# A change to a kernel

A Trainium2 kernel in raw Bass. Each change is traced through the code before it is run; then its result is given, and at the end why.

## The inputs

From the reference program:

~~~python
D_MODEL = 1024
BATCH = 1
SEQ = 512
DEPTH = 2
DEC_BATCH = 8
DEC_SEQ = 8
PAST_LEN = 2048
PAGE_SIZE = 128
N_MIXERS = 2
HEAD_DIM = 64
MIX_W = D_MODEL
MEM_HEADS = 4
MEM_W = MEM_HEADS * HEAD_DIM
N_MEM = 256
FOX_W = MIX_W - MEM_W
FOX_HEADS = FOX_W // HEAD_DIM
CONV_CH = MIX_W - MEM_W
CONV_WIDTH = 31
D_FF = ((8 * D_MODEL + 3 * 256 - 1) // (3 * 256)) * 256
Q_BLOCK = 128
N_CONV_LAYERS = (DEPTH + 1) // 2
N_FOX_LAYERS = DEPTH // 2
FORGET_BIAS_MIN = 3.0
FORGET_BIAS_MAX = 12.0
EPS = 1e-6
NEG_INF = -1e30
kernel_name = 'hybrid_conformer_conv_fox_memory_decoder_step'
~~~

The reference program's inputs, by name, type and shape:

~~~text
x_prompt: float32 [1, 512, 1024]
x_sample: float32 [8, 8, 1024]
cache_conv: float32 [1, 8, 30, 768]
cache_fox_k: float32 [1, 160, 128, 12, 64]
cache_fox_v: float32 [1, 160, 128, 12, 64]
cache_fox_logf: float32 [1, 160, 128, 12]
cache_mem_k: float32 [2, 8, 256, 4, 64]
cache_mem_v: float32 [2, 8, 256, 4, 64]
page_table: int32 [8, 16]
mem_prompt: float32 [1, 256, 1024]
norm1: float32 [2, 1024]
conv_w_in: float32 [1, 1024, 1792]
conv_dw: float32 [1, 31, 768]
conv_dw_b: float32 [1, 768]
conv_ln_g: float32 [1, 768]
conv_ln_b: float32 [1, 768]
fox_w_in: float32 [1, 1024, 2572]
fox_b_f: float32 [1, 12]
fox_q_norm: float32 [1, 64]
fox_k_norm: float32 [1, 64]
mem_norm: float32 [2, 1024]
w_mem_kv: float32 [2, 1024, 512]
mem_q_norm: float32 [2, 64]
mem_k_norm: float32 [2, 64]
w_out: float32 [2, 1024, 1024]
norm2: float32 [2, 1024]
w_gate_up: float32 [2, 1024, 5632]
w_down: float32 [2, 2816, 1024]
~~~

## The kernel

This version passes the check below. Parts that the changes do not touch are left out, as marked.

~~~python
from contextlib import ExitStack
import concourse.bass as bass
from concourse import mybir
ALU = mybir.AluOpType
ACT = mybir.ActivationFunctionType
F32 = mybir.dt.float32
F32R = mybir.dt.float32r
I32 = mybir.dt.int32
AX_X = mybir.AxisListType.X
P = 128
EPS = 1e-6
NEG = -1e30
# ... lines 13 to 26 left out
def build(nc, x_prompt, x_sample, cache_conv, cache_fox_k, cache_fox_v, cache_fox_logf,
# ... lines 28 to 32 left out
    SEQ, D = x_prompt.shape[1:]
    NB, NQ = x_sample.shape[:2]
    NS = NB * NQ
    T = SEQ + NS
    HT = T // 2
    KD = D // P
    TT = SEQ // P
    W = conv_dw.shape[1]
    H = W - 1
    CH = conv_dw.shape[2]
    KC = CH // P
    DF = w_down.shape[1]
    KF = DF // P
    KF2 = KF // 2
# ... lines 47 to 50 left out
    MH = cache_mem_k.shape[3]
    NM = mem_prompt.shape[1]
    MT = NM // P
    MW = MH * DH
    MP = MH // 2
    GS = 4
    GR = NB // GS
    ROWS = NH * NQ
    QR = 4 * NQ
# ... lines 60 to 70 left out
    N_MEM = 4
    C_WO0 = C_MEM0 + N_MEM
# ... lines 73 to 89 left out
    MEM_UNITS = [("mem", hp, t, NM) for hp in range(MP) for t in range(TT)]
    FOX_UNITS = [("fox", hp, t, (t + 1) * P) for hp in range(HP) for t in range(TT)]
    with ExitStack() as ctx:
        def sem(name):
            return ctx.enter_context(nc.semaphore(name))
# ... lines 95 to 106 left out
        aH = sb("aH", [P, KD, T], F32R)
        aL = sb("aL", [P, KD, T], F32R)
# ... lines 109 to 112 left out
        sq = sb("sq", [P, 2, T])
        tmp = sb("tmp", [P, 2, T])
        rb = sb("rb", [P, T])
        ident = sb("ident", [P, P])
        ones = sb("ones", [P, P])
        blocks = sb("blocks", [P, P])
        after = sb("after", [P, P])
        V_N1, V_N2, V_MEM = 0, 2 * KD, 4 * KD
        V_DWB, V_LNG, V_LNB = 6 * KD, 6 * KD + KC, 6 * KD + 2 * KC
        V_MQ = 6 * KD + 3 * KC
        N_VEC = V_MQ + 4
        vec = sb("vec", [P, N_VEC])
        dw_at = top[0]
        dw = sb("dw", [P, KC, W])
        eps = sb("eps", [P, 3])
# ... lines 128 to 162 left out
        yc, o = at("yc", [P, KC, T], o)
        mb0, _, o0 = memory_buffers(0, o, None, None)
# ... lines 165 to 210 left out
        S, o = at("S", [ROWS, NPAST + NS], o)
# ... lines 212 to 220 left out
        for c in range(RING):
            if c == RING - 1:
                buffer, ring_end = at(f"vring{c}", [P, CPG, CH], ring_end)
            else:
                buffer, o = at(f"vring{c}", [P, CPG, CH], o)
            vring.append(buffer)
        assert ring_end <= ring_at + 4 * 6 * LARGE
        os_, o = at("os_", [ROWS, 4 * DH], o)
        L1_END = o
        ystage, _ = at("ystage", [P, 2, D], BASE)
        MBS = (mb0, mb1)
# ... lines 232 to 237 stand in the diff
        raw_in = [sem(f"raw_in{s}") for s in range(2)]
        ks_in, vs_in = sem("ks_in"), sem("vs_in")
        k_in = [sem(f"k_in{s}") for s in range(RING)]
        v_in = [sem(f"v_in{s}") for s in range(RING)]
        lf_in = sem("lf_in")
        hi_done, lo_done, w_used, acc_ready, acc_free = (sem(n) for n in ("hi_done", "lo_done", "w_used", "acc_ready", "acc_free"))
        consts = sem("consts")
        consts1 = sem("consts1")
        vchain = sem("vchain")
        diag_ready, taps_ready, y_begun = sem("diag_ready"), sem("taps_ready"), sem("y_begun")
        ysq_used, swish_done, usc_done = sem("ysq_used"), sem("swish_done"), sem("usc_done")
        x_new, sq_done, sq_used, ss_ready = (sem(n) for n in ("x_new", "sq_done", "sq_used", "ss_ready"))
        sq_added = sem("sq_added")
# ... lines 251 to 257 stand in the diff
        at_s, at_max, at_exp, at_prob, at_pv, at_hi, at_lo = (sem(n) for n in ("at_s", "at_max", "at_exp", "at_prob", "at_pv", "at_hi", "at_lo"))
        qd_done, oT_ready, oT_hi = sem("qd_done"), sem("oT_ready"), sem("oT_hi")
        silu_done, g_done, gH_done, gL_done = (sem(n) for n in ("silu_done", "g_done", "gH_done", "gL_done"))
        e_done, zab_done, c_ready, c_done, stage_done = (sem(n) for n in ("e_done", "zab_done", "c_ready", "c_done", "stage_done"))
        qx_done, lftot_done, rx_done = (sem(n) for n in ("qx_done", "lftot_done", "rx_done"))
        kt_ready, kt_ev_v, kt_ev_a, kt_used = (sem(n) for n in ("kt_ready", "kt_ev_v", "kt_ev_a", "kt_used"))
        sc_ready, sc_free, sn_ready, sn_free = (sem(n) for n in ("sc_ready", "sc_free", "sn_ready", "sn_free"))
        smax_done, sexp_done, pt_ready, pt_free, o_ready, o_done = (sem(n) for n in ("smax_done", "sexp_done", "pt_ready", "pt_free", "o_ready", "o_done"))
        k_used, v_used = sem("k_used"), sem("v_used")
        stored = sem("stored")
        k_stored = [sem(f"k_stored{s}") for s in range(2)]
        y_stored = [sem(f"y_stored{s}") for s in range(2)]
# ... lines 270 to 274 left out
        def _(dve):
            steps = Steps(vchain)
            tr = [0]
            def link(instruction):
                steps.inc(instruction)
                dve.wait_ge(vchain, steps.value())
            def lo(n0, i=0):
                s, size = n0 % 2, chunk_size(n0)
                dve.wait_ge(hi_done, n0 + 1 + 2 * i)
                nc.vector.tensor_tensor(wL[s][:, 0:size], raw[:, s, 0:size], wH[s][:, 0:size].bitcast(F32),
                                        ALU.subtract).then_inc(lo_done, 1)
# ... lines 286 to 290 left out
            def norm(r):
# ... lines 292 to 294 left out
                for k in range(KD + 1):
                    if k < KD:
                        if KD * r + k >= 2:
                            dve.wait_ge(a_ready, KD * r + k - 1)
                        nc.vector.scalar_tensor_tensor(out=tmp[:, k % 2], in0=xT[:, k], scalar=vec[:, gain + k:gain + k + 1],
                                                       in1=rb[:], op0=ALU.mult, op1=ALU.mult).then_inc(v_done, 1)
# ... lines 301 to 304 left out
            def finish_head(z0, out, gain, h0, i=0):
                dve.wait_ge(head_root, h0 + 1 + 2 * i)
                link(nc.vector.reciprocal(rb[:], rb[:]))
                nc.vector.scalar_tensor_tensor(out=out, in0=tmp[:, z0 % 2], scalar=vec[:, gain:gain + 1], in1=rb[:],
                                               op0=ALU.mult, op1=ALU.mult).then_inc(hn_done, 1)
# ... lines 310 to 316 left out
            def memory_split(l, g):
# ... lines 318 to 328 left out
                nc.vector.tensor_tensor(mb["mL"][:, 2 * g:2 * g + 2, :].rearrange("p k n -> p (k n)"), mb["stage"][:, g % 2, :],
                                        mb["mH"][:, 2 * g:2 * g + 2, :].rearrange("p k n -> p (k n)").bitcast(F32),
                                        ALU.subtract).then_inc(mL_done, 1)
# ... lines 332 to 336 left out
            def memory_kv(l):
                mb = MBS[l]
                dve.wait_ge(kvsq_done, l + 1)
                (nc.vector.tensor_reduce(stat[:, 36:36 + MT * MH].rearrange("p (t h) -> p t h", t=MT),
                                             sq[:, :, 0:MW].rearrange("p t (h d) -> p t h d", h=MH), AX_X, ALU.add)).then_inc(kss_done, 1)
                dve.wait_ge(k_root, l + 1)
                link(nc.vector.reciprocal(stat[:, 44:44 + MT * MH], stat[:, 44:44 + MT * MH]))
                for t in range(MT):
                    link(nc.vector.tensor_tensor(mb["km"][:, t].rearrange("p (h d) -> p h d", h=MH),
                                                 ps[:, t, 0:MW].rearrange("p (h d) -> p h d", h=MH),
                                                 stat[:, 44 + MH * t:44 + MH * t + MH].unsqueeze(2).broadcast_to([P, MH, DH]), ALU.mult))
                    last = nc.vector.tensor_tensor(mb["km"][:, t].rearrange("p (h d) -> p h d", h=MH),
                                                   mb["km"][:, t].rearrange("p (h d) -> p h d", h=MH),
                                                   gk_row[:, l:l + 1, :].broadcast_to([P, MH, DH]), ALU.mult)
                last.then_inc(kv_done, 1)
                bank = group()
# ... lines 353 to 372 stand in the diff
                    dve.wait_ge(at_hi, h0 + i + 1)
                    nc.vector.tensor_tensor(aL[:, tile, t * P:(t + 1) * P], ps[:, 4 + u % 2, 0:P],
                                            aH[:, tile, t * P:(t + 1) * P].bitcast(F32), ALU.subtract).then_inc(at_lo, 1)
# ... lines 376 to 384 left out
                def scale(i):
                    u, keys = u0 + i, units[i][3]
                    st = stat[:, 8 * (u % 2):8 * (u % 2) + 8]
                    dve.wait_ge(at_exp, u + 1)
                    link(nc.vector.reciprocal(st[:, 4:6], st[:, 2:4]))
                    for e in range(2):
                        last = nc.vector.tensor_scalar(mb["prob"][:, u % 2, e, 0:keys], mb["prob"][:, u % 2, e, 0:keys],
                                                       st[:, 4 + e:5 + e], None, ALU.mult)
                    last.then_inc(at_prob, 1)
                scale(0)
                for i, (kind, hp, t, keys) in enumerate(units):
                    u = u0 + i
                    if kind == "mem":
# ... lines 398 to 400 left out
                    else:
                        for e in range(2):
# ... lines 403 to 416 stand in the diff
                    u = u0 + G
                    st = stat[:, 8 * (u % 2):8 * (u % 2) + 8]
                    if G:
                        dve.wait_ge(at_s, u)
                    for hp in range(MP):
                        for e in range(2):
                            r = slice(DH * e, DH * e + DH)
                            col = (2 * hp + e) * NQ
                            src = mb["qm"][r, hp, SEQ + G * GS * NQ:SEQ + (G + 1) * GS * NQ].rearrange("p (b q) -> p b q", b=GS)
                            last = nc.vector.tensor_copy(mb["qd"][r, :, hp, col:col + NQ], src)
                    last.then_inc(qd_done, 1)
                    for b in range(GS):
# ... lines 429 to 436 stand in the diff
                                            ALU.mult).then_inc(at_prob, 1)
                    bank = group()
                    nc.vector.tensor_copy(mb["pT"][:, 0, 0:MT, :].rearrange("p k q -> p (k q)"), bank[:, 0:MT * P]).then_inc(tr_free, 1)
                    dve.wait_ge(at_pv, u + 1)
                    nc.vector.tensor_copy(mb["o"][:], ps[:, 4 + u % 2, 0:MW]).then_inc(at_lo, 1)
                    marks["sample memory", l, G] = tr[0]
                    bank = group()
                    dve.wait_ge(oT_hi, GR * l + G + 1)
                    for s in range(MP):
                        for e in range(2):
                            r = slice(DH * e, DH * e + DH)
                            src = bank[r, s * P:(s + 1) * P].rearrange("p (b h q) -> p b h q", b=GS, h=MH)[:, :, 2 * s + e, :]
                            to = slice(SEQ + G * GS * NQ, SEQ + (G + 1) * GS * NQ)
                            last = nc.vector.tensor_tensor(aL[r, KC + s, to].rearrange("p (b q) -> p b q", b=GS), src,
                                                           aH[r, KC + s, to].rearrange("p (b q) -> p b q", b=GS).bitcast(F32), ALU.subtract)
                    last.then_inc(tr_free, 1)
            def residual(c0, per_tile, r):
                if r < 4:
                    link(nc.vector.memset(rb[:], 0.0))
                added = (KD - 1) * (r - 1)
                def tile(j0, i):
                    for s in range(per_tile):
                        n0 = c0 + per_tile * j0 + s + 1
                        if n0 < C_END:
                            lo(n0, i if per_tile == 1 else 2 * i)
                    dve.wait_ge(w_used, c0 + per_tile * (j0 + 1) + 2 * per_tile * i)
                    x = xT[:, bass.ds(j0 + 2 * i, 1), :].rearrange("p o (a n) -> p (o a) n", a=2)
                    nc.vector.tensor_tensor(x, x, acc(j0 % 2), ALU.add).then_inc(x_new, 1)
                    if r < 4 and j0:
                        dve.wait_ge(sq_done, KD * r + j0 + 2 * i)
                        if j0 > 1:
                            dve.wait_ge(sq_added, added + j0 - 1 + 2 * i)
                        nc.vector.tensor_tensor(rb[:], rb[:], sq[:, (j0 - 1) % 2], ALU.add).then_inc(sq_added, 1)
                for j in range(2):
                    tile(j, 0)
                with dve.Fori(0, KD // 2 - 2) as i:
                    for j in range(2, 4):
                        tile(j, i)
                for j in range(KD - 2, KD):
                    tile(j, 0)
            def ffn(l):
                c0, g0 = C_GU[l], l * KF
                def tile(f0, i):
                    lo(c0 + 2 * f0 + 1, 2 * i)
                    lo(c0 + 2 * f0 + 2, 2 * i)
                    dve.wait_ge(silu_done, g0 + f0 + 1 + 2 * i)
                    dve.wait_ge(w_used, c0 + 2 * f0 + 2 + 4 * i)
                    if g0 + f0 >= 2:
                        dve.wait_ge(gL_done, g0 + f0 - 1 + 2 * i)
                    nc.vector.tensor_tensor(halves(tmp[:, f0 % 2]), acc(2 * (f0 % 2) + 1), halves(sq[:, f0 % 2]),
                                            ALU.mult).then_inc(g_done, 1)
                    dve.wait_ge(gH_done, g0 + f0 + 1 + 2 * i)
                    f = bass.ds(f0 + 2 * i, 1)
                    nc.vector.tensor_tensor(gL[:, f, :].rearrange("p o n -> p (o n)"), tmp[:, f0 % 2],
                                            gH[:, f, :].rearrange("p o n -> p (o n)").bitcast(F32), ALU.subtract).then_inc(gL_done, 1)
# ... lines 492 to 538 left out
            def taps(c0, i, first, end):
# ... lines 540 to 545 left out
                for j in range(first, end):
# ... lines 547 to 558 left out
                    else:
                        last.then_inc(y_done, 1)
            MIDDLE = (PE_TAPS + W) // 2
            def conv_tile(c0, i=0):
                glu(c0, i)
                lo(C_CONV + 2 * c0 + 3, 2 * i)
                if c0 >= 2:
                    taps(c0 - 2, i, PE_TAPS, MIDDLE)
                lo(C_CONV + 2 * c0 + 4, 2 * i)
                if c0 >= 2:
                    taps(c0 - 2, i, MIDDLE, W)
# ... lines 570 to 598 left out
                    taps(KC - 1, 0, 2 * PE_TAPS + third * (i - 1), 2 * PE_TAPS + third * i if i < 3 else W)
            taps(KC - 2, 0, 2 * PE_TAPS, 2 * PE_TAPS + 3)
            dve.wait_ge(taps_ready, KC)
# ... lines 602 to 623 stand in the diff
            residual(C_DN0, 2, 2)
            norm(2)
            dve.wait_ge(consts1, CONSTS1)
            link(nc.vector.memset(work[:, 0], 0.0))
            link(nc.vector.memset(lfd[:], 0.0))
            link(nc.vector.memset(qx[:], 0.0))
            Z = MP
            lo(C_FOX + 1)
            lo(C_FOX + 2)
            dve.wait_ge(hn_ready, Z + 1)
            nc.vector.tensor_copy(work[:, 0, 0:TT * NH], ps[:, 4, 0:TT * NH])
            nc.vector.tensor_copy(work[0:NS, 0, TT * NH:], ps[0:NS, 4, TT * NH:(TT + 1) * NH]).then_inc(hn_done, 1)
            dve.wait_ge(hn_done, Z + 1)
            nc.vector.scalar_tensor_tensor(out=work[:, 1], in0=work[:, 0], scalar=-1.0, in1=work[:, 0],
                                           op0=ALU.mult, op1=ALU.max).then_inc(zab_done, 1)
# ... lines 639 to 735 left out
            def output(b):
                dve.wait_ge(oT_hi, GR * 2 + 1 + b)
                for s in range(2):
                    for e in range(2):
# ... lines 740 to 742 left out
                        src = ps[r, 6, s * ROWS:(s + 1) * ROWS].rearrange("p (j c) -> p j c", c=QR)[:, :, col:col + NQ]
# ... lines 744 to 796 left out
        def _(act):
# ... lines 798 to 803 left out
            def square(r, j0, i=0):
                act.wait_ge(x_new, KD * (r - 1) + j0 + 1 + 2 * i)
                if j0 >= 2:
                    act.wait_ge(sq_added, (KD - 1) * (r - 1) + j0 - 1 + 2 * i)
                x = xT[:, bass.ds(j0 + 2 * i, 1), :].rearrange("p o n -> p (o n)")
                nc.scalar.activation(sq[:, j0 % 2], x, ACT.Square).then_inc(sq_done, 1)
            def norm(r):
                act.wait_ge(ss_ready, r + 1)
                nc.scalar.activation(halves(rb[:]), ps[:, 4:6, 0:HT], ACT.Sqrt, bias=eps[:, 0:1]).then_inc(norm_root, 1)
                for k in range(KD):
                    act.wait_ge(v_done, KD * r + k + 1)
                    nc.scalar.activation(aH[:, k], tmp[:, k % 2], ACT.Copy).then_inc(vH_done, 1)
            def head_tile(z0, i=0):
# ... lines 817 to 821 left out
                nc.scalar.activation(halves(sq[:, z0 % 2]), acc(z0 % 2), ACT.Square).then_inc(z_done, 1)
            def head_norm(z0, i=0):
# ... lines 824 to 826 left out
                nc.scalar.activation(halves(rb[:]), ps[:, 4:6, 0:HT], ACT.Sqrt, bias=eps[:, 1:2]).then_inc(head_root, 1)
            def memory_rows(l):
                mb = MBS[l]
                act.wait_ge(mem_in, 16 * (l + 1))
                for t in range(MT):
                    nc.scalar.activation(mb["stage"][:].rearrange("p s n -> p (s n)"), mb["mem"][:, t],
                                         ACT.Square, accum_out=stat[:, 32 + t:33 + t]).then_inc(ms_done, 1)
                    act.wait_ge(ms_done, MT * l + t + 1)
                nc.scalar.activation(stat[:, 34:34 + MT], stat[:, 32:32 + MT], ACT.Sqrt, bias=eps[:, 0:1]).then_inc(mem_root, 1)
# ... lines 836 to 840 left out
            def memory_kv(l):
# ... lines 842 to 844 left out
                nc.scalar.activation(sq[:, :, 0:MW], ps[:, 0:MT, 0:MW], ACT.Square).then_inc(kvsq_done, 1)
                act.wait_ge(kss_done, l + 1)
                nc.scalar.activation(stat[:, 44:44 + MT * MH], stat[:, 36:36 + MT * MH], ACT.Sqrt, bias=eps[:, 1:2]).then_inc(k_root, 1)
            def exps(u, unit, mb):
                kind, hp, t, keys = unit
# ... lines 850 to 860 stand in the diff
                    u = u0 + i
                    if i + 2 < len(units):
                        exps(u + 2, units[i + 2], mb)
# ... lines 864 to 876 stand in the diff
                    bank = ps[:, 6 + g % 2, :]
                    for s in range(MP):
                        for e in range(2):
                            r = slice(DH * e, DH * e + DH)
                            src = bank[r, s * P:(s + 1) * P].rearrange("p (b h q) -> p b h q", b=GS, h=MH)[:, :, 2 * s + e, :]
                            to = slice(SEQ + G * GS * NQ, SEQ + (G + 1) * GS * NQ)
                            last = nc.scalar.activation(aH[r, KC + s, to].rearrange("p (b q) -> p b q", b=GS), src, ACT.Copy)
                    last.then_inc(oT_hi, 1)
            def residual(c0, per_tile, r):
                def tile(j0, i):
                    for s in range(per_tile):
                        n0 = c0 + per_tile * j0 + s + 1
                        if n0 < C_END:
                            hi(n0, i if per_tile == 1 else 2 * i)
                    if r < 4:
                        square(r, j0, i)
                for j in range(2):
                    tile(j, 0)
                with act.Fori(0, KD // 2 - 2) as i:
                    for j in range(2, 4):
                        tile(j, i)
                for j in range(KD - 2, KD):
                    tile(j, 0)
            def ffn(l):
                c0, g0 = C_GU[l], l * KF
                def tile(f0, i):
                    hi(c0 + 2 * f0 + 1, 2 * i)
                    hi(c0 + 2 * f0 + 2, 2 * i)
                    if g0 + f0 >= 2:
                        act.wait_ge(g_done, g0 + f0 - 1 + 2 * i)
                    nc.scalar.activation(halves(sq[:, f0 % 2]), acc(2 * (f0 % 2)), ACT.Silu).then_inc(silu_done, 1)
                    act.wait_ge(g_done, g0 + f0 + 1 + 2 * i)
                    f = bass.ds(f0 + 2 * i, 1)
                    nc.scalar.activation(gH[:, f, :].rearrange("p o n -> p (o n)"), tmp[:, f0 % 2], ACT.Copy).then_inc(gH_done, 1)
# ... lines 911 to 939 left out
            for j in range(KD):
# ... lines 941 to 943 left out
                nc.scalar.activation(sq[:, j % 2], xT[:, j], ACT.Square).then_inc(sq_done, 1)
            norm(0)
            def y_begin(c0, i=0):
                c = c0 + 2 * i
                act.wait_ge(taps_ready, c0 + 1 + 2 * i)
                bias = vec[:, bass.ds(V_DWB + c0 + 2 * i, 1)]
                y = yc[:, bass.ds(c, 1), :].rearrange("p o n -> p (o n)")
                nc.scalar.activation(y[:, 0:SEQ], ps[:, 4 * (c0 % 2), 0:SEQ], ACT.Identity, bias=bias)
                nc.scalar.activation(y[:, SEQ:T], ps[:, 4 * (c0 % 2) + 1, 0:NS], ACT.Identity, bias=bias).then_inc(y_begun, 1)
            def gate(c0, i=0):
# ... lines 954 to 956 left out
                nc.scalar.activation(halves(sq[:, c0 % 2]), acc(2 * (c0 % 2) + 1), ACT.Sigmoid).then_inc(sig_done, 1)
# ... lines 958 to 983 left out
            last.then_inc(usc_done, 1)
            head_norm(1)
# ... lines 986 to 1000 stand in the diff
                act.wait_ge(swish_done, c + 1)
                nc.scalar.activation(aH[:, c], yc[:, c], ACT.Copy).then_inc(mixf_done, 1)
            residual(C_WO0, 1, 1)
            norm(1)
            ffn(0)
            residual(C_DN0, 2, 2)
            norm(2)
            Z = MP
            hi(C_FOX + 1)
            act.wait_ge(w_used, C_FOX + 1)
            nc.scalar.activation(tmp[0:NH, Z % 2, :].rearrange("p (a n) -> p a n", a=2), acc(Z % 2)[0:NH], ACT.Identity,
                                 bias=bf[:, 0:1]).then_inc(z_done, 1)
# ... lines 1013 to 1015 left out
            nc.scalar.activation(work[:, 1], work[:, 1], ACT.Exp, scale=-1.0).then_inc(e_done, 1)
# ... lines 1017 to 1049 left out
            def output(b):
                act.wait_ge(oT_ready, b + 1)
                for s in range(2):
                    for e in range(2):
# ... lines 1054 to 1056 left out
                        src = ps[r, 6, s * ROWS:(s + 1) * ROWS].rearrange("p (j c) -> p j c", c=QR)[:, :, col:col + NQ]
# ... lines 1058 to 1084 left out
        def _(pe):
            tr = [0]
            def transposes(jobs):
# ... lines 1088 to 1092 left out
                for src in jobs:
# ... lines 1094 to 1096 left out
                    last = nc.tensor.transpose(ps[0:m, 6 + g % 2, col:col + n], src, ident[0:n, 0:n])
                    col += n
                last.then_inc(tr_ready, 1)
                return g
            def product(n0, i, slot, H_, L_, k0, ks, first, last, ready=None):
                s = n0 % 2
# ... lines 1103 to 1109 stand in the diff
                            for h in range(2):
                                mm = nc.tensor.matmul(ps[:, 2 * slot + h, 0:HT], weights[:, w], a[:, k0 + k, h * HT:(h + 1) * HT],
                                                      start=(first and k == 0 and weights is wH[s] and a is H_),
                                                      stop=(last and k == ks - 1 and weights is wL[s]))
                mm.then_inc(w_used, 1)
            def sum_squares(r):
                pe.wait_ge(sq_added, (KD - 1) * r)
                pe.wait_ge(sq_done, KD * (r + 1))
                for n, src in enumerate((rb[:], sq[:, (KD - 1) % 2])):
# ... lines 1119 to 1133 stand in the diff
                        tile(j, i)
                if r < 4:
                    sum_squares(r)
            def ffn(l):
                c0, g0 = C_GU[l], l * KF
                def tile(f0, i=0, ready=None):
                    if g0 + f0 >= 2:
# ... lines 1141 to 1147 stand in the diff
                        tile(f, i)
                pe.wait_ge(gL_done, KF * (l + 1))
            def head_sums(z0, i=0):
# ... lines 1151 to 1180 left out
            def scores(u, unit, mb):
                kind, hp, t, keys = unit
                if u >= 2:
                    pe.wait_ge(at_exp, u - 1)
                for e in range(2):
# ... lines 1186 to 1193 stand in the diff
                    pe.wait_ge(tr_free, tr[0] - 1)
                    h = 2 * hp + e
# ... lines 1196 to 1202 stand in the diff
                    scores(u0 + i, units[i], mb)
                for i, (kind, hp, t, keys) in enumerate(units):
                    u = u0 + i
                    pe.wait_ge(at_prob, u + 1)
                    if kind == "mem":
                        transposes([mb["prob"][:, u % 2, e, k * P:(k + 1) * P] for e in range(2) for k in range(MT)])
                    else:
                        for e in range(2):
                            transposes([mb["prob"][:, u % 2, e, k * P:(k + 1) * P] for k in range(t + 1)])
                    if i + 2 < len(units):
                        scores(u + 2, units[i + 2], mb)
                    pe.wait_ge(tr_free, tr[0])
                    if u >= 2:
                        pe.wait_ge(at_lo, u - 1)
                    n = keys // P
                    for k in range(n):
                        for e in range(2):
                            head = slice((2 * hp + e) * DH, (2 * hp + e + 1) * DH)
                            v = vtok[:, k, head] if kind == "fox" else mb["vm"][:, k, head]
                            mm = nc.tensor.matmul(ps[DH * e:DH * e + DH, 4 + u % 2, 0:P], v, mb["pT"][:, e, k, :],
                                                  start=(k == 0), stop=(k == n - 1))
# ... lines 1224 to 1229 stand in the diff
                    u = u0 + G
                    pe.wait_ge(ks_in, 16 * (GR * l + G + 1))
                    for b in range(GS):
                        transposes([mb["ks"][:, b, k, hp * P:(hp + 1) * P] for hp in range(MP) for k in range(MT)])
                    pe.wait_ge(qd_done, GR * l + G + 1)
                    pe.wait_ge(tr_free, tr[0])
# ... lines 1236 to 1242 stand in the diff
                    transposes([mb["prob"][:, u % 2, 0, k * P:(k + 1) * P] for k in range(MT)])
                    pe.wait_ge(tr_free, tr[0])
                    pe.wait_ge(at_lo, u - 1)
                    pe.wait_ge(vs_in, 16 * (GR * l + G + 1))
                    for k in range(MT):
                        for b in range(GS):
                            mm = nc.tensor.matmul(ps[QR * b:QR * b + QR, 4 + u % 2, 0:MW], mb["pT"][:, 0, k, QR * b:QR * b + QR],
                                                  mb["vs"][:, b, k, :], start=(k == 0), stop=(k == MT - 1), skip_group_check=True,
                                                  tile_position=(0, QR * b))
                    mm.then_inc(at_pv, 1)
                    pe.wait_ge(at_lo, u + 1)
                    transposes([mb["o"][:, s * P:(s + 1) * P] for s in range(MP)])
# ... lines 1255 to 1268 left out
            pe.wait_ge(hist_in, 16 * GR)
# ... lines 1270 to 1272 left out
            def conv_tile(c0, i=0, ready=None):
                if c0 >= 2:
                    pe.wait_ge(y_begun, c0 - 1 + 2 * i)
                for s in range(2):
                    product(C_CONV + 2 * c0 + s, 2 * i, 2 * (c0 % 2) + s, aH, aL, 0, KD, True, True, None if s else ready)
            def taps(c0, i=0):
# ... lines 1279 to 1282 left out
                for j in range(n):
                    uj = uP[:, c, j:j + SEQ].rearrange("p o n -> p (o n)")
                    sj = uS[:, c, :, j:j + NQ].rearrange("p o b n -> p (o b) n")
                    w = (diag, diag2)[j // PE_TAPS][:, c0 % 2, j % PE_TAPS]
                    nc.tensor.matmul(ps[:, 4 * (c0 % 2), 0:SEQ], w, uj, start=(j == 0), stop=(j == n - 1))
# ... lines 1288 to 1294 stand in the diff
            conv_tile(1)
            taps(0)
            with pe.Fori(0, KC // 2 - 2) as i:
                for c in range(2, 4):
                    conv_tile(c, i)
# ... lines 1300 to 1309 left out
            def state(n):
# ... lines 1311 to 1313 left out
                else:
                    G = n // 2 - 1
# ... lines 1316 to 1322 left out
                    state(2 * i - 1)
            memory_chunks(0, beside_memory)
# ... lines 1325 to 1354 stand in the diff
            for t in range(TT + 1):
                n = P if t < TT else NS
                mm = nc.tensor.transpose(ps[0:n, 4, t * NH:(t + 1) * NH], tmp[0:NH, Z % 2, t * P:t * P + n], ident[0:NH, 0:NH])
# ... lines 1358 to 1380 left out
            def k_rows(t):
                n = P if t < TT else NS
                if t == 0:
                    head_sums(Z + N_FOX - 1)
                    pe.wait_ge(hn_done, Z + 2 * HP + 1)
                for first, count in ((0, 4), (4, HP - 4)):
                    transposes([qkT[:, HP + hp, t * P:t * P + n] for hp in range(first, first + count)])
            pe.wait_ge(z_done, Z + N_FOX)
# ... lines 1389 to 1535 left out
        def _(sp):
# ... lines 1537 to 1577 left out
            def keys(c, first, read=None):
# ... lines 1579 to 1599 left out
        def _(pool):
# ... lines 1601 to 1718 left out
            def values(c, first):
# ... lines 1720 to 1745 left out
def kernel(**inputs):
# ... lines 1747 to 1756 left out
    _, S_, D_ = inputs["x_prompt"].shape
    NB_, NQ_ = inputs["x_sample"].shape[:2]
    _, H_, C_ = inputs["cache_conv"].shape[1:]
    NH_, DH_ = inputs["cache_fox_k"].shape[3:]
    L_, _, NM_, MH_, _ = inputs["cache_mem_k"].shape
# ... lines 1762 to 1769 left out
~~~

## The check

Each version is built for the chip and then run in the instruction-level simulator with its race detector on. The run must end, and the outputs must be finite and agree with the reference within bounds. A version can fail by a data race, a semaphore race, a deadlock, NaN or inf, wrong values, a read of memory that it has not written, or a refusal by the build. The simulator fills memory that was never written with NaN and refuses most reads of bytes that still belong to an earlier tile.

## Change 1, to the kernel above

~~~diff
--- before.py
+++ after.py
@@ -232,6 +232,8 @@
         ps = ctx.enter_context(nc.psum_tensor("ps", [P, 8, 512], F32))
         def acc(slot):
             return ps[:, 2 * slot:2 * slot + 2, 0:HT]
+        def score_bank(u, e, keys):
+            return ps[:, 2 * (u % 2) + e, 0:keys]
         def halves(ap):
             return ap.rearrange("p (a n) -> p a n", a=2)
         x_in, vec_in, hist_in, mem_in, pages_in = (sem(n) for n in ("x_in", "vec_in", "hist_in", "mem_in", "pages_in"))
@@ -251,7 +253,7 @@
         v_done, vH_done, a_ready = (sem(n) for n in ("v_done", "vH_done", "a_ready"))
         tr_ready, tr_free = sem("tr_ready"), sem("tr_free")
         sig_done, sig_used, u_done, y_done, ysq_done, ln_ready = (sem(n) for n in ("sig_done", "sig_used", "u_done", "y_done", "ysq_done", "ln_ready"))
-        lny_done, mixf_done = sem("lny_done"), sem("mixf_done")
+        mean_done, lny_done, mixf_done = sem("mean_done"), sem("lny_done"), sem("mixf_done")
         norm_root, head_root, ln_root, mem_root, kss_done, k_root = (sem(n) for n in ("norm_root", "head_root", "ln_root", "mem_root", "kss_done", "k_root"))
         z_done, hn_ready, hn_done = (sem(n) for n in ("z_done", "hn_ready", "hn_done"))
         ms_done, mn_done, mt_done, mH_done, mL_done, kvsq_done, kv_done = (sem(n) for n in ("ms_done", "mn_done", "mt_done", "mH_done", "mL_done", "kvsq_done", "kv_done"))
@@ -353,20 +355,22 @@
                 nc.vector.tensor_copy(mb["kmT"][:].rearrange("p a n -> p (a n)"), bank).then_inc(tr_free, 1)
             def top_of(u, unit, mb):
                 kind, hp, t, keys = unit
-                banks = ps[:, 2 * (u % 2):2 * (u % 2) + 2, 0:keys]
                 st = stat[:, 8 * (u % 2):8 * (u % 2) + 8]
                 dve.wait_ge(at_s, u + 1)
                 if kind == "fox":
                     for e in range(2):
                         c_q = ctok[:, t, 2 * hp + e:2 * hp + e + 1]
-                        last = nc.vector.scalar_tensor_tensor(out=mb["prob"][:, u % 2, e, 0:keys], in0=banks[:, e, :], scalar=c_q,
+                        last = nc.vector.scalar_tensor_tensor(out=mb["prob"][:, u % 2, e, 0:keys],
+                                                              in0=score_bank(u, e, keys), scalar=c_q,
                                                               in1=ncb[:, hp % 2, e, 0:keys], op0=ALU.add, op1=ALU.add)
                     link(last)
                     diagonal = mb["prob"][:, u % 2, :, keys - P:keys]
                     link(nc.vector.tensor_tensor(diagonal, diagonal, maskd[:].unsqueeze(1).broadcast_to([P, 2, P]), ALU.add))
-                    banks = mb["prob"][:, u % 2, :, 0:keys]
-                nc.vector.tensor_reduce(st[:, 0:2], banks, AX_X, ALU.max, negate=True).then_inc(at_max, 1)
-            def attend(u0, units, mb, h0):
+                    values = mb["prob"][:, u % 2, :, 0:keys]
+                else:
+                    values = ps[:, 2 * (u % 2):2 * (u % 2) + 2, 0:keys]
+                nc.vector.tensor_reduce(st[:, 0:2], values, AX_X, ALU.max, negate=True).then_inc(at_max, 1)
+            def attend(u0, units, mb, h0, beside=lambda i: None):
                 def out_lo(i):
                     kind, hp, t, keys = units[i]
                     tile, u = (hp if kind == "fox" else KC + hp), u0 + i
@@ -403,14 +407,17 @@
                             bank = group()
                             nc.vector.tensor_copy(mb["pT"][:, e, 0:t + 1, :].rearrange("p k q -> p (k q)"),
                                                   bank[:, 0:keys]).then_inc(tr_free, 1)
+                    if i:
+                        out_lo(i - 1)
                     if i + 1 < len(units):
                         scale(i + 1)
                     if i + 2 < len(units):
                         top_of(u + 2, units[i + 2], mb)
                     if kind == "fox" and t == 0 and hp + 1 < HP:
                         broadcast_c(hp + 1)
-                    out_lo(i)
-            def sample_memory(l, u0):
+                    beside(i)
+                out_lo(len(units) - 1)
+            def sample_memory(l, u0, beside=lambda G: None):
                 mb = MBS[l]
                 link(nc.vector.memset(mb["qd"][:], 0.0))
                 for G in range(GR):
@@ -429,8 +436,9 @@
                         bank = group()
                         nc.vector.tensor_copy(mb["ksT"][:, b].rearrange("p a n -> p (a n)"), bank).then_inc(tr_free, 1)
                     marks["ksT", l, G] = tr[0]
+                    beside(G)
                     dve.wait_ge(at_s, u + 1)
-                    nc.vector.tensor_reduce(st[:, 0:1], ps[:, 2 * (u % 2), 0:NM], AX_X, ALU.max, negate=True).then_inc(at_max, 1)
+                    nc.vector.tensor_reduce(st[:, 0:1], ps[:, u % 2, 0:NM], AX_X, ALU.max, negate=True).then_inc(at_max, 1)
                     dve.wait_ge(at_exp, u + 1)
                     link(nc.vector.reciprocal(st[:, 4:5], st[:, 2:3]))
                     nc.vector.tensor_scalar(mb["prob"][:, u % 2, 0, 0:NM], mb["prob"][:, u % 2, 0, 0:NM], st[:, 4:5], None,
@@ -602,22 +610,35 @@
             finish_head(0, mb0["qm"][:, 0], V_MQ, 0)
             memory_chunks(0, beside_memory)
             memory_kv(0)
-            attend(0, MEM_UNITS, mb0, 0)
-            sample_memory(0, len(MEM_UNITS))
-            u = len(MEM_UNITS) + GR
             dve.wait_ge(ln_ready, 1)
-            link(nc.vector.tensor_scalar(halves(rb[:]), ps[:, 0:2, 0:HT], 1.0 / CH, None, ALU.mult))
-            for c in range(KC):
-                nc.vector.tensor_tensor(yc[:, c], yc[:, c], rb[:], ALU.subtract).then_inc(lny_done, 1)
-            dve.wait_ge(ln_root, 1)
-            link(nc.vector.reciprocal(rb[:], rb[:]))
-            for c in range(KC + 1):
-                if c < KC:
+            nc.vector.tensor_scalar(halves(rb[:]), ps[:, 4:6, 0:HT], 1.0 / CH, None, ALU.mult).then_inc(mean_done, 1)
+            dve.wait_ge(mean_done, 1)
+            def layer_norm(i):
+                squares = tmp[:, 0]
+                if i < KC // 2:
+                    for c in (2 * i, 2 * i + 1):
+                        nc.vector.tensor_tensor(yc[:, c], yc[:, c], rb[:], ALU.subtract).then_inc(lny_done, 1)
+                if 0 < i <= KC // 2:
+                    for c in (2 * i - 2, 2 * i - 1):
+                        dve.wait_ge(ysq_done, c + 1)
+                        if c == 0:
+                            nc.vector.tensor_copy(squares, sq[:, c % 2]).then_inc(ysq_used, 1)
+                        else:
+                            dve.wait_ge(ysq_used, c)
+                            nc.vector.tensor_tensor(squares, squares, sq[:, c % 2], ALU.add).then_inc(ysq_used, 1)
+            def normalise(G):
+                if G == 0:
+                    dve.wait_ge(ln_root, 1)
+                    link(nc.vector.reciprocal(rb[:], rb[:]))
+                for c in range(G * KC // GR, (G + 1) * KC // GR):
                     nc.vector.scalar_tensor_tensor(out=yc[:, c], in0=yc[:, c], scalar=vec[:, V_LNG + c:V_LNG + c + 1], in1=rb[:],
                                                    op0=ALU.mult, op1=ALU.mult).then_inc(lny_done, 1)
-                if c:
-                    dve.wait_ge(mixf_done, c)
-                    nc.vector.tensor_tensor(aL[:, c - 1], yc[:, c - 1], aH[:, c - 1].bitcast(F32), ALU.subtract).then_inc(stage_done, 1)
+            attend(0, MEM_UNITS, mb0, 0, layer_norm)
+            sample_memory(0, len(MEM_UNITS), normalise)
+            u = len(MEM_UNITS) + GR
+            for c in range(KC):
+                dve.wait_ge(mixf_done, c + 1)
+                nc.vector.tensor_tensor(aL[:, c], yc[:, c], aH[:, c].bitcast(F32), ALU.subtract).then_inc(stage_done, 1)
             residual(C_WO0, 1, 1)
             norm(1)
             ffn(0)
@@ -850,11 +871,11 @@
                 st = stat[:, 8 * (u % 2):8 * (u % 2) + 8]
                 act.wait_ge(at_max, u + 1)
                 for e in range(2):
-                    src = mb["prob"][:, u % 2, e, 0:keys] if kind == "fox" else ps[:, 2 * (u % 2) + e, 0:keys]
+                    src = mb["prob"][:, u % 2, e, 0:keys] if kind == "fox" else score_bank(u, e, keys)
                     last = nc.scalar.activation(mb["prob"][:, u % 2, e, 0:keys], src, ACT.Exp, bias=st[:, e:e + 1],
                                                 accum_out=st[:, 2 + e:3 + e])
                 last.then_inc(at_exp, 1)
-            def attend(u0, units, mb):
+            def attend(u0, units, mb, beside=lambda i: None):
                 for i in range(2):
                     exps(u0 + i, units[i], mb)
                 for i, (kind, hp, t, keys) in enumerate(units):
@@ -864,13 +885,14 @@
                     tile = hp if kind == "fox" else KC + hp
                     act.wait_ge(at_pv, u + 1)
                     nc.scalar.activation(aH[:, tile, t * P:(t + 1) * P], ps[:, 4 + u % 2, 0:P], ACT.Copy).then_inc(at_hi, 1)
+                    beside(i)
             def sample_memory(l, u0):
                 mb = MBS[l]
                 for G in range(GR):
                     u = u0 + G
                     st = stat[:, 8 * (u % 2):8 * (u % 2) + 8]
                     act.wait_ge(at_max, u + 1)
-                    nc.scalar.activation(mb["prob"][:, u % 2, 0, 0:NM], ps[:, 2 * (u % 2), 0:NM], ACT.Exp, bias=st[:, 0:1],
+                    nc.scalar.activation(mb["prob"][:, u % 2, 0, 0:NM], ps[:, u % 2, 0:NM], ACT.Exp, bias=st[:, 0:1],
                                          accum_out=st[:, 2:3]).then_inc(at_exp, 1)
                     g = marks["sample memory", l, G]
                     act.wait_ge(tr_ready, g + 1)
@@ -986,15 +1008,17 @@
             for i in range(1, N_MEM):
                 hi(C_MEM0 + 1 + i)
             memory_kv(0)
-            attend(0, MEM_UNITS, mb0)
-            sample_memory(0, len(MEM_UNITS))
-            for c in range(KC):
-                act.wait_ge(lny_done, c + 1)
-                if c >= 2:
-                    act.wait_ge(ysq_used, c - 1)
-                nc.scalar.activation(sq[:, c % 2], yc[:, c], ACT.Square).then_inc(ysq_done, 1)
+            def layer_norm(i):
+                if i < KC // 2:
+                    for c in (2 * i, 2 * i + 1):
+                        act.wait_ge(lny_done, c + 1)
+                        if c >= 2:
+                            act.wait_ge(ysq_used, c - 1)
+                        nc.scalar.activation(sq[:, c % 2], yc[:, c], ACT.Square).then_inc(ysq_done, 1)
+            attend(0, MEM_UNITS, mb0, layer_norm)
             act.wait_ge(ln_ready, 2)
             nc.scalar.activation(halves(rb[:]), ps[:, 2:4, 0:HT], ACT.Sqrt, bias=eps[:, 2:3], scale=1.0 / CH).then_inc(ln_root, 1)
+            sample_memory(0, len(MEM_UNITS))
             for c in range(KC):
                 act.wait_ge(lny_done, KC + c + 1)
                 nc.scalar.activation(yc[:, c], yc[:, c], ACT.Silu, bias=vec[:, V_LNB + c:V_LNB + c + 1]).then_inc(swish_done, 1)
@@ -1103,7 +1127,8 @@
                 pe.wait_ge(lo_done, n0 + 1 + 2 * i)
                 for k in range(ks):
                     if ready is not None:
-                        pe.wait_ge(a_ready, ready + k + 1)
+                        limit = KC if ready[0] is stage_done else KD
+                        pe.wait_ge(ready[0], ready[1] + min(k + 1, limit))
                     w = slice(k * P, (k + 1) * P)
                     for weights, acts in ((wH[s], (H_, L_)), (wL[s], (H_,))):
                         for a in acts:
@@ -1119,15 +1144,15 @@
                     for h in range(2):
                         mm = nc.tensor.matmul(ps[:, 4 + h, 0:HT], ones[:], src[:, h * HT:(h + 1) * HT], start=(n == 0), stop=(n == 1))
                 mm.then_inc(ss_ready, 1)
-            def residual(c0, per_tile, r, k0s):
-                def tile(j0, i=0):
+            def residual(c0, per_tile, r, k0s, ready=None):
+                def tile(j0, i=0, ready=None):
                     if j0 >= 2:
                         pe.wait_ge(x_new, KD * (r - 1) + j0 - 1 + 2 * i)
                     H_, L_ = (aH, aL) if per_tile == 1 else (gH, gL)
                     for s in range(per_tile):
                         product(c0 + per_tile * j0 + s, i if per_tile == 1 else 2 * i, j0 % 2, H_, L_, k0s[s],
-                                KD if per_tile == 1 else KF2, s == 0, s == per_tile - 1)
-                tile(0)
+                                KD if per_tile == 1 else KF2, s == 0, s == per_tile - 1, ready)
+                tile(0, ready=ready)
                 tile(1)
                 with pe.Fori(0, KD // 2 - 1) as i:
                     for j in range(2, 4):
@@ -1141,7 +1166,7 @@
                         pe.wait_ge(g_done, g0 + f0 - 1 + 2 * i)
                     for s in range(2):
                         product(c0 + 2 * f0 + s, 2 * i, 2 * (f0 % 2) + s, aH, aL, 0, KD, True, True, None if s else ready)
-                tile(0, ready=KD * (2 * l + 1))
+                tile(0, ready=(a_ready, KD * (2 * l + 1)))
                 tile(1)
                 with pe.Fori(0, KF2 - 1) as i:
                     for f in range(2, 4):
@@ -1186,8 +1211,7 @@
                     r = slice(DH * e, DH * e + DH)
                     q = qkT[r, hp, t * P:(t + 1) * P] if kind == "fox" else mb["qm"][r, hp, t * P:(t + 1) * P]
                     k = qkT[r, HP + hp, 0:keys] if kind == "fox" else mb["kmT"][r, hp, :]
-                    out = ps[:, 2 * (u % 2) + e, 0:keys]
-                    mm = nc.tensor.matmul(out, q, k, start=True, stop=True)
+                    mm = nc.tensor.matmul(score_bank(u, e, keys), q, k, start=True, stop=True)
                 mm.then_inc(at_s, 1)
             def broadcast_c(hp):
                 for e in range(2):
@@ -1196,7 +1220,7 @@
                     nc.tensor.matmul(ps[:, 6 + tr[0] % 2, :], ident[0:DH, h:h + 1].broadcast_to([DH, P]), ncT[0:DH, :],
                                      start=True, stop=True).then_inc(tr_ready, 1)
                     tr[0] += 1
-            def attend(u0, units, mb):
+            def attend(u0, units, mb, beside=lambda i: None):
                 if units[0][0] == "fox":
                     broadcast_c(0)
                 for i in range(2):
@@ -1224,6 +1248,7 @@
                     mm.then_inc(at_pv, 1)
                     if kind == "fox" and t == 0 and hp + 1 < HP:
                         broadcast_c(hp + 1)
+                    beside(i)
             def sample_memory(l, u0):
                 mb = MBS[l]
                 for G in range(GR):
@@ -1236,7 +1261,7 @@
                     pe.wait_ge(at_exp, u - 1)
                     for hp in range(MP):
                         for b in range(GS):
-                            mm = nc.tensor.matmul(ps[QR * b:QR * b + QR, 2 * (u % 2), 0:NM], mb["qd"][:, b, hp, :], mb["ksT"][:, b, hp, :],
+                            mm = nc.tensor.matmul(ps[QR * b:QR * b + QR, u % 2, 0:NM], mb["qd"][:, b, hp, :], mb["ksT"][:, b, hp, :],
                                                   start=(hp == 0), stop=(hp == MP - 1), skip_group_check=True, tile_position=(0, QR * b))
                     mm.then_inc(at_s, 1)
                     pe.wait_ge(at_prob, u + 1)
@@ -1288,7 +1313,7 @@
                     mm = nc.tensor.matmul(ps[:, 4 * (c0 % 2) + 1, 0:NS].rearrange("p (b n) -> p b n", b=NB), w, sj,
                                           start=(j == 0), stop=(j == n - 1))
                 mm.then_inc(taps_ready, 1)
-            conv_tile(0, ready=0)
+            conv_tile(0, ready=(a_ready, 0))
             for g in range(KD // 2):
                 memory_rows(0, g)
             pe.wait_ge(tr_free, tr[0])
@@ -1325,30 +1350,30 @@
             memory_kv(0)
             pe.wait_ge(hn_done, MP)
             pe.wait_ge(tr_free, tr[0])
+            pe.wait_ge(y_done, KC)
+            for c in range(KC):
+                for h in range(2):
+                    mm = nc.tensor.matmul(ps[:, 4 + h, 0:HT], ones[:], yc[:, c, h * HT:(h + 1) * HT], start=(c == 0), stop=(c == KC - 1))
+            mm.then_inc(ln_ready, 1)
+            pe.wait_ge(mean_done, 1)
             attend(0, MEM_UNITS, mb0)
+            pe.wait_ge(ysq_used, KC)
+            pe.wait_ge(at_exp, len(MEM_UNITS))
+            for h in range(2):
+                mm = nc.tensor.matmul(ps[:, 2 + h, 0:HT], ones[:], tmp[:, 0, h * HT:(h + 1) * HT], start=True, stop=True)
+            mm.then_inc(ln_ready, 1)
             sample_memory(0, len(MEM_UNITS))
-            pe.wait_ge(y_done, KC)
             pe.wait_ge(at_exp, len(MEM_UNITS) + GR)
-            for source, bank in ((yc, 0), (sq, 2)):
-                for c in range(KC):
-                    if bank:
-                        pe.wait_ge(ysq_done, c + 1)
-                    src = yc[:, c] if not bank else sq[:, c % 2]
-                    for h in range(2):
-                        mm = nc.tensor.matmul(ps[:, bank + h, 0:HT], ones[:], src[:, h * HT:(h + 1) * HT], start=(c == 0), stop=(c == KC - 1))
-                    if bank and c < KC - 1:
-                        mm.then_inc(ysq_used, 1)
-                mm.then_inc(ln_ready, 1)
-            pe.wait_ge(stage_done, KC)
+            pe.wait_ge(at_lo, len(MEM_UNITS) + GR)
             pe.wait_ge(tr_free, tr[0])
-            residual(C_WO0, 1, 1, (0,))
+            residual(C_WO0, 1, 1, (0,), (stage_done, 0))
             ffn(0)
             residual(C_DN0, 2, 2, (0, KF2))
             Z = MP
             def tile(z0, i=0, ready=None):
                 pe.wait_ge(z_done, z0 - 1 + 2 * i)
                 product(C_FOX - Z + z0, i, z0 % 2, aH, aL, 0, KD, True, True, ready)
-            tile(Z, ready=KD * 2)
+            tile(Z, ready=(a_ready, KD * 2))
             tile(Z + 1)
             pe.wait_ge(z_done, Z + 1)
             pe.wait_ge(hn_done, Z)
~~~

### Trace

1. Hunks in order.
- `score_bank`: alias for banks `2*(u%2)+e`, unchanged addresses. New semaphore `mean_done`.
- DVE `top_of`: same operands. DVE `attend`: `out_lo` lags one unit, `beside(i)` added.
- `sample_memory` on DVE, ACT, PE: score bank `2*(u%2)` becomes `u%2`; DVE gets `beside(G)`.
- DVE main: mean read from banks 4:6 before `attend`; subtract and square-sum into `tmp[:, 0]` inside `attend`; `normalise` inside `sample_memory`; `ysq_used` now incremented by DVE.
- ACT: squares inside `attend`; Sqrt of banks 2:4 before `sample_memory`.
- PE: `ready` becomes a pair; mean matmuls into banks 4, 5; variance matmuls into banks 2, 3; `wait_ge(stage_done, KC)` replaced by per-k waits plus `at_lo`.

Numbers: KD=8, KC=6, MP=2, TT=4, 8 MEM_UNITS, GR=2, T=576, HT=288, NM=256.

2. Mean into banks 4, 5. Are those banks free at the new position? PE first waits `hn_done >= MP`, `tr_free`, `y_done >= KC`. The taps of c0=5 use banks 4, 5 and `y_begin` reads them; `y_done` 6 comes from DVE `taps`, whose opening waits are left out. `head_norm` reads `ps[:, 4:6]`; `finish_head` increments `hn_done` after `head_root`, so `hn_done >= 2` covers both reads. 288 fp32 fits a bank.

3. DVE writes `rb` with the mean. Earlier `rb` users: ACT `head_norm(1)` write, then `finish_head` read with `then_inc(hn_done)`. PE waits `hn_done >= 2`, then increments `ln_ready`, which DVE waits for: chain complete. `dve.wait_ge(mean_done, 1)` covers the same-engine read-after-write for the subtracts. PE's first PV into bank 4 follows `pe.wait_ge(mean_done, 1)`. `yc` is overwritten only after `ln_ready` 1, attached to the last mean matmul; the Trainium skill, TensorE page, states matmuls complete in program order.

4. Lagged `out_lo`: deadlock? `out_lo(i-1)` sits after the pT copy of unit i. PE at unit i waits `tr_free`, then `at_lo >= u-1`; for u=2 that is `out_lo(0)`, issued in trip 1. `out_lo(i-1)` needs `at_hi >= i`, needing `at_pv >= i`, and ACT's `exps(i+1)` before it, needing `top_of(i+1)` from DVE trip i-1. All earlier. Last: `out_lo(7)` gives `at_lo`=8. In FOX, PE's `broadcast_c(hp+1)` comes after PV(u), which needs `out_lo(u-2)`, issued before DVE's `broadcast_c`. No cycle.

5. `layer_norm` counts. DVE trips 0,1,2 subtract c=(0,1),(2,3),(4,5): `lny_done` reaches 6. ACT `beside(0)` squares c=0,1 after `lny_done` 1,2. DVE trip 1 waits `ysq_done` 1,2; between lie `out_lo(0)`, `scale(2)`, `top_of(3)`, needing `at_hi` 1 and `exps(2)`, both before ACT `beside(0)`. ACT `beside(1)`: c=2 waits `ysq_used >= 1`, c=3 `>= 2`, given in DVE trip 1, which needs nothing from ACT's trip 1. DVE trip 2's `scale(3)` needs `exps(3)`, in ACT trip 1. Trip 3 adds c=4,5: `ysq_used`=6=KC. `dve.wait_ge(ysq_used, c)` chains the in-place adds. The semaphore now has one incrementing engine, as the PE increments are removed.

6. `sq` and `tmp[:, 0]` prior users. `sq` was read by DVE's `tensor_reduce` in `memory_kv` (`kss_done`), which ACT waits on before its own squares. ACT's own `kvsq` write precedes that. `tmp[:, 0]` was read by `finish_head(0)` and is covered by `hn_done` → `ln_ready` → DVE wait. Its first access is the `tensor_copy` write at c=0. Next writer is `norm(1)`, after `residual`, whose `w_used` waits come after the variance matmul in PE order.

7. Variance into banks 2, 3. Last reader is `exps(7)` (odd u: banks 2, 3); `pe.wait_ge(at_exp, 8)` covers it, and `top_of(7)` precedes it via `at_max`. Sum of squared centred values, scale 1/CH: same quantity, summed first over tiles then partitions. fp32 `ones` and `tmp` operands match `sum_squares`' dtypes, both plain F32 SBUF, N=288.

8. Do sample scores collide with ACT's Sqrt of banks 2:4? u=8→bank 0, u=9→bank 1, moved consistently on all three engines. Bank 0 last read by `exps(6)`: `at_exp >= 7`. Bank 1 likewise `exps(6)`; u=9 waits `at_exp >= 8`. Layer 1: the mem/sample order there is left out; for even u0, bank 1 at u0+1 was read by `exps(u0-2)`, bank 0 likewise, covered by `at_exp >= u-1`. All unit counts (8, 2, 24) are even, so u0 is even. `start=(hp == 0)` groups sit in separate quadrants, 32 partitions each.

9. ACT Sqrt writes `rb` after `ln_ready` 2 ← `ysq_used` 6 ← `ysq_done` 6 ← `lny_done` 6, so all subtract reads of `rb` are done. `normalise(0)` waits `ln_root`; ACT reaches it after its `attend`, needing `at_pv` 8, independent of DVE's sample work. PE's variance matmul precedes its sample transposes that DVE's `group()` awaits. No cycle. `normalise` covers c=0..2, 3..5; `lny_done` 7..12 match `KC + c + 1`. RAW on `yc[:, c]` is covered by the `ln_root` chain. Banks 2, 3 are rewritten by `tile(1)`; `tile(0)` first waits `stage_done` 6, downstream of the Sqrt.

10. Removed `pe.wait_ge(stage_done, KC)`. k=0..5 wait `stage_done` 1..6, k=6,7 wait 6. Prompt columns of tiles 6, 7: `at_lo` and `at_hi` covered by `at_lo >= 10`. Sample columns: DVE's last `aL[r, KC+s, to]` write increments `tr_free` after `oT_hi`; `pe.wait_ge(tr_free, tr[0])` covers both. Bank 0, 1 writes of `tile(0)` follow `at_exp >= 10`. Is 6 an exact count? `stage_done` is declared beside layer-1 semaphores, but the old code waited `KC` here, so nothing increments it earlier. `stage_done` c+1 follows `mixf_done` c+1, so `aH[:, c]` is written. `ready` is passed only to the unlooped `tile(0)`; `per_tile=2` gets None. Other callers of `product` with `ready` in left-out lines cannot be checked; the `tile(Z, ...)` caller is updated.

11. `rb` memset in `residual`: last read is `normalise(1)` c=5; DVE waits `mixf_done` 6 ← `swish_done` ← `lny_done` 12. Ordered. `pe.wait_ge(at_lo, u-1)` for u=8 bank 4 needs `out_lo(6)`: `at_lo` 7, correct; u=9 needs 8, `out_lo(7)`.

12. Aliasing: `yc` is allocated before `mb0` from the running offset `o`, so it does not overlap the attention buffers now used concurrently. `aH[:, c]` writes stay after `sample_memory`. `a_ready` limit KD: `min(k+1, 8)` equals k+1.

13. Weighing. No printed line shows an unordered pair, a cycle or a count mismatch. The riskiest new accesses are the mean matmul into banks 4, 5, closed by `hn_done >= MP` and `y_done >= KC` with part of the chain left out, and the variance matmul into banks 2, 3, closed by `pe.wait_ge(at_exp, len(MEM_UNITS))`. The forecast is a pass; a residual data race is the likeliest alternative.

Verdict before the run: it passes the check (chance of passing: 72 in 100).

### Result

The version passed the check.

## Why change 1 passed

A near version failed with a data race:

~~~text
PsumBankConflict: PSUM bank conflict (core 0): DVE READ(ps) and the earlier PE WRITE(ps) both use PSUM bank 0, partitions 0-31, and nothing orders them: the earlier instruction is PE instruction #984 and engine DVE is only synchronized with PE instructions through #983.
Prior Instruction I-6240 :  PE Matmult out=[dt.float32@ps_set+256:[[4096, 128], [1, 256]]] in=[dt.float32@kmT0_79_set:[[512, 64], [1, 256]], dt.float32@qm0_80_set+128:[[1152, 64], [1, 128]]] start_tensor_calc=True stop_tensor_calc=True tile_size=(64, 128) tile_position=(0, 0) 
[cut]
~~~

From that version to this one (the hunks that bear on the fault; 6 others are left out):

~~~diff
--- before.py
+++ after.py
@@ -233,8 +233,6 @@
         def acc(slot):
             return ps[:, 2 * slot:2 * slot + 2, 0:HT]
-        def score_bank(kind, u, e, keys):
-            if kind == "fox":
-                return ps[:, 2 * (u % 2) + e, 0:keys]
-            return ps[:, e, (u % 2) * NM:(u % 2 + 1) * NM]
+        def score_bank(u, e, keys):
+            return ps[:, 2 * (u % 2) + e, 0:keys]
         def halves(ap):
             return ap.rearrange("p (a n) -> p a n", a=2)
@@ -371,5 +369,5 @@
                     values = mb["prob"][:, u % 2, :, 0:keys]
                 else:
-                    values = ps[:, 0:2, (u % 2) * NM:(u % 2 + 1) * NM]
+                    values = ps[:, 2 * (u % 2):2 * (u % 2) + 2, 0:keys]
                 nc.vector.tensor_reduce(st[:, 0:2], values, AX_X, ALU.max, negate=True).then_inc(at_max, 1)
             def attend(u0, units, mb, h0, beside=lambda i: None):
@@ -865,5 +872,5 @@
                 act.wait_ge(at_max, u + 1)
                 for e in range(2):
-                    src = mb["prob"][:, u % 2, e, 0:keys] if kind == "fox" else score_bank(kind, u, e, keys)
+                    src = mb["prob"][:, u % 2, e, 0:keys] if kind == "fox" else score_bank(u, e, keys)
                     last = nc.scalar.activation(mb["prob"][:, u % 2, e, 0:keys], src, ACT.Exp, bias=st[:, e:e + 1],
                                                 accum_out=st[:, 2 + e:3 + e])
@@ -1206,5 +1212,5 @@
                     q = qkT[r, hp, t * P:(t + 1) * P] if kind == "fox" else mb["qm"][r, hp, t * P:(t + 1) * P]
                     k = qkT[r, HP + hp, 0:keys] if kind == "fox" else mb["kmT"][r, hp, :]
-                    mm = nc.tensor.matmul(score_bank(kind, u, e, keys), q, k, start=True, stop=True)
+                    mm = nc.tensor.matmul(score_bank(u, e, keys), q, k, start=True, stop=True)
                 mm.then_inc(at_s, 1)
             def broadcast_c(hp):
@@ -1345,19 +1351,16 @@
             pe.wait_ge(hn_done, MP)
             pe.wait_ge(tr_free, tr[0])
-            def layer_norm(i):
-                if i == 0:
-                    pe.wait_ge(y_done, KC)
-                if i <= KC // 2:
-                    for c in range(KC) if i == 0 else range(2 * i - 2, 2 * i):
-                        if i:
-                            pe.wait_ge(ysq_done, c + 1)
-                        src = sq[:, c % 2] if i else yc[:, c]
-                        for h in range(2):
-                            mm = nc.tensor.matmul(ps[:, 2 + h, 0:HT], ones[:], src[:, h * HT:(h + 1) * HT], start=(c == 0), stop=(c == KC - 1))
-                        if c == KC - 1:
-                            mm.then_inc(ln_ready, 1)
-                        elif i:
-                            mm.then_inc(ysq_used, 1)
-            attend(0, MEM_UNITS, mb0, layer_norm)
+            pe.wait_ge(y_done, KC)
+            for c in range(KC):
+                for h in range(2):
+                    mm = nc.tensor.matmul(ps[:, 4 + h, 0:HT], ones[:], yc[:, c, h * HT:(h + 1) * HT], start=(c == 0), stop=(c == KC - 1))
+            mm.then_inc(ln_ready, 1)
+            pe.wait_ge(mean_done, 1)
+            attend(0, MEM_UNITS, mb0)
+            pe.wait_ge(ysq_used, KC)
+            pe.wait_ge(at_exp, len(MEM_UNITS))
+            for h in range(2):
+                mm = nc.tensor.matmul(ps[:, 2 + h, 0:HT], ones[:], tmp[:, 0, h * HT:(h + 1) * HT], start=True, stop=True)
+            mm.then_inc(ln_ready, 1)
             sample_memory(0, len(MEM_UNITS))
             pe.wait_ge(at_exp, len(MEM_UNITS) + GR)
~~~

The tight place is the score banks. `score_bank` returns `ps[:, 2 * (u % 2) + e, 0:keys]`: even units use banks 0 and 1, odd units banks 2 and 3. PE issues `scores` for units 0 and 1 back to back, and DVE's `top_of` waits only `dve.wait_ge(at_s, u + 1)`, so neighbouring units must not share a bank.

The near version packed both units into `ps[:, e, (u % 2) * NM:(u % 2 + 1) * NM]` and kept layer-norm sums in banks 2 and 3. The message's `ps_set+256` and `qm0_80_set+128` give column 256 of bank 0 and t=1: unit 1, e=0. The DVE read is likely unit 0's max reduce, synchronized only through #983.

The rule comes from the message, and the Trainium skill, PSUM — Partial Sum Buffer, agrees: two engines on one bank and quadrant collide even at disjoint columns.

This version borrows banks only outside `attend`. The mean uses banks 4 and 5, and `pe.wait_ge(mean_done, 1)` holds PE until DVE has read them. The variance enters banks 2 and 3 after `pe.wait_ge(at_exp, len(MEM_UNITS))`, the Exp of unit 7. A chip run: not run.

The trace in hindsight. Steps 3, 7 and 8 decided it: `mean_done` frees banks 4 and 5, `at_exp` 8 frees banks 2 and 3, and sample units 8 and 9 move to banks 0 and 1, clear of the Sqrt. Step 1 noted the unchanged `score_bank` addresses, but no step said that neighbouring units need separate banks, which is where the near version broke.

Resting on left-out lines: step 2 (the waits in DVE `taps`), step 8 (layer 1 order), step 10 (other `product` callers) and step 12 (the body of `memory_buffers`). The pass settles these four doubts for the simulator only.

To carry over. When a change moves extra matmul sums into a pipelined attention loop, list each PSUM bank's writer and readers per unit. Two units in flight on the same partitions, with nothing ordering one engine's access after the other's, need separate banks, not separate columns of one bank, and a borrowed bank needs a wait that covers its last reader.
